# A change to a kernel

A Trainium2 kernel in raw Bass. Each change is traced through the code before it is run; then its result is given, and at the end why.

## The inputs

From the reference program:

~~~python
D_MODEL = 2048
BATCH = 1
SEQ = 512
DEPTH = 1
DEC_BATCH = 8
DEC_SEQ = 8
PAST_LEN = 4096
PAGE_SIZE = 128
CONV_DIM = D_MODEL
CONV_WIDTH = 3
GLA_HEADS = 4
GLA_DK_TOT = D_MODEL // 2
GLA_DV_TOT = D_MODEL
GLA_DK = GLA_DK_TOT // GLA_HEADS
GLA_DV = GLA_DV_TOT // GLA_HEADS
GLA_RANK = 16
GLA_TAU = 16.0
GLA_CHUNK = 64
NORM_EPS = 1e-6
SPLITS = (D_MODEL, D_MODEL, CONV_DIM, CONV_DIM, CONV_DIM, CONV_DIM,
          GLA_DK_TOT, GLA_DK_TOT, GLA_DV_TOT, GLA_DV_TOT, GLA_RANK)
IN_WIDTH = 2 * D_MODEL + 4 * CONV_DIM + 2 * GLA_DK_TOT + 2 * GLA_DV_TOT + GLA_RANK
kernel_name = "hybrid_shortconv_gla_step"
_drawn_inputs = setup_inputs
def setup_inputs(seed: int = 0) -> dict:
    key = jax.random.key(seed)
    ks = jax.random.split(key, 16)
    f32 = jnp.float32
    x_prompt = jax.random.normal(ks[0], (BATCH, SEQ, D_MODEL), f32)
    x_sample = jax.random.normal(ks[1], (DEC_BATCH, DEC_SEQ, D_MODEL), f32)
    state_conv = jax.random.normal(ks[2], (DEPTH, DEC_BATCH, CONV_WIDTH - 1, CONV_DIM), f32)
    state_gla = 0.5 * jax.random.normal(ks[3], (DEPTH, DEC_BATCH, GLA_HEADS, GLA_DK, GLA_DV), f32)
    norm_g = 1.0 + 0.02 * jax.random.normal(ks[4], (DEPTH, D_MODEL), f32)
    w_in = jax.random.normal(ks[5], (DEPTH, D_MODEL, IN_WIDTH), f32) * D_MODEL ** -0.5
    conv_w = jax.random.normal(ks[6], (DEPTH, CONV_WIDTH, CONV_DIM), f32) * CONV_WIDTH ** -0.5
    w_alpha2 = jax.random.normal(ks[7], (DEPTH, GLA_RANK, GLA_DK_TOT), f32) * GLA_RANK ** -0.5
    b_alpha = 0.01 * jax.random.normal(ks[8], (DEPTH, GLA_DK_TOT), f32)
    gla_norm_g = 1.0 + 0.02 * jax.random.normal(ks[9], (DEPTH, GLA_DV), f32)
    w_branch_a = jax.random.normal(ks[10], (DEPTH, CONV_DIM, D_MODEL), f32) * CONV_DIM ** -0.5
    w_branch_b = jax.random.normal(ks[11], (DEPTH, GLA_DV_TOT, D_MODEL), f32) * GLA_DV_TOT ** -0.5
    w_out = jax.random.normal(ks[12], (DEPTH, D_MODEL, D_MODEL), f32) * D_MODEL ** -0.5
    final_norm_g = 1.0 + 0.02 * jax.random.normal(ks[13], (D_MODEL,), f32)
    return {"x_prompt": x_prompt, "x_sample": x_sample, "state_conv": state_conv,
            "state_gla": state_gla, "norm_g": norm_g, "w_in": w_in, "conv_w": conv_w,
            "w_alpha2": w_alpha2, "b_alpha": b_alpha, "gla_norm_g": gla_norm_g,
            "w_branch_a": w_branch_a, "w_branch_b": w_branch_b, "w_out": w_out,
            "final_norm_g": final_norm_g}
def setup_inputs(seed=0):
    import zlib
    import numpy as np
    out = dict(_drawn_inputs(seed))
    spreads = {}
    factors = {'b_alpha': 8.0, 'gla_norm_g': 8.0, 'final_norm_g': 2.773}
    for name, (base, spread) in spreads.items():
        noise = np.random.default_rng([zlib.crc32(name.encode()), seed]).standard_normal(out[name].shape)
        drawn = base * np.exp(spread * noise) if base else spread * noise
        out[name] = __import__('jax').numpy.asarray(drawn.astype(out[name].dtype))
    for name, factor in factors.items():
        out[name] = (out[name] * factor).astype(out[name].dtype)
    return out
~~~

## The kernel

This version passes the check below. Parts that the changes do not touch are left out, as marked.

~~~python
from contextlib import ExitStack
import concourse.bass as bass
from concourse import mybir
ALU = mybir.AluOpType
ACT = mybir.ActivationFunctionType
AX_X = mybir.AxisListType.X
F32 = mybir.dt.float32
F32R = mybir.dt.float32r
U8 = mybir.dt.uint8
P = 128
EPS = 1e-6
TAU = 16.0
LEVELS = [64, 32, 16, 8, 4, 2, 1]
NLEVEL = len(LEVELS) + 1
STEPS = (["q"] * 2 + ["k"] * 2 + ["v"] * 4 + ["conv_c", "conv_x", "conv_b", "conv_g"] * 4
         + ["gla_gate"] * 4 + ["gate_a"] * 4 + ["gate_b"] * 4)
NSTEP = len(STEPS)
LAST_READER = {"q": "act", "k": "act", "v": "act", "conv_c": "act", "gate_a": "act", "gate_b": "act",
               "conv_x": "dve", "conv_b": "dve", "conv_g": "dve", "gla_gate": "dve"}
def hybrid_kernel(nc, x_prompt, x_sample, state_conv, state_gla, norm_g, w_in, conv_w, w_alpha2,
                  b_alpha, gla_norm_g, w_branch_a, w_branch_b, w_out, final_norm_g,
                  const_f32,
                  y_prompt, y_sample, new_conv_prompt, new_gla_prompt, new_conv_sample, new_gla_sample):
    D = x_prompt.shape[2]
    TP = x_prompt.shape[1]
    NS, LS = x_sample.shape[0], x_sample.shape[1]
    TS = NS * LS
    T = TP + TS
    H, DK, DV = state_gla.shape[2:]
    RANK = w_alpha2.shape[1]
    KT = D // P
    NT = TP // P
    KK, VV = DK // P, DV // P
    CH = KT // H
    UNIT = KT * P
    SCALED_BY_DVE, SCALED_BY_ACT = (0, 1, 2), (3, 4)
    HALF = T // 2
    LAST = T - P
    S0 = P - TS
    NB = NT + NS
# ... lines 41 to 53 left out
    za_d = nc.dram_tensor("za_d", [KT, P, 2, T], F32R, kind="Internal").ap()
    zb_d = nc.dram_tensor("zb_d", [KT, P, 2, T], F32R, kind="Internal").ap()
    gate_d = nc.dram_tensor("gate_d", [2, KT, P, T], F32, kind="Internal").ap()
    ma_d = nc.dram_tensor("ma_d", [KT, P, T], F32, kind="Internal").ap()
    ctx = ExitStack()
    with ctx:
# ... lines 60 to 62 left out
        ctx.enter_context(nc.sbuf_tensor("arena", [P, arena_bytes // 4], F32))
        size = {F32: 4, F32R: 4, U8: 1}
        cursor = {"at": base}
        def put(name, shape, dt):
            t = nc.alloc_sbuf_tensor_at(name, shape, dt, offset=cursor["at"])
            n = size[dt]
            for s in shape[1:]:
                n *= s
            cursor["at"] += (n + 31) // 32 * 32
            return t
        raw = [put(f"raw{n}", [P, UNIT], F32) for n in range(2)]
        w_hi = [put(f"w_hi{n}", [P, UNIT], F32R) for n in range(2)]
        w_lo = [put(f"w_lo{n}", [P, UNIT], F32R) for n in range(2)]
# ... lines 76 to 78 left out
        stat = put("stat", [P, 64], F32)
        eps = put("eps", [P, 1], F32)
# ... lines 81 to 84 left out
        act_y = put("act_y", [P, KT, 2, T], F32R)
        y_end = cursor["at"]
        g_at = cursor["at"]
        act_x = put("act_x", [P, KT, 2, T], F32R)
# ... lines 89 to 94 left out
        x_rows = put("x_rows", [P, NT + 1, D], F32)
        vec_rows = put("vec_rows", [P, P], F32)
        conv_rows = put("conv_rows", [2 * NS, D], F32)
        g_rows = put("g_rows", [P, D], F32)
# ... lines 99 to 114 left out
        rstd = put("rstd", [P, P], F32)
# ... lines 116 to 119 left out
        lr_t = put("lr_t", [P, T], F32)
# ... lines 121 to 127 left out
        acc = [ctx.enter_context(nc.psum_tensor(f"acc{n}", [P, 1024], F32)) for n in range(2)]
        bank = ctx.enter_context(nc.psum_tensor("bank", [P, 4, 512], F32))
        A0 = 512 - HALF
        cbal, cconv, cgla = 0, 8, 8 + 3 * KT
        NVEC = cgla + VV
        G4 = 4
        NXT = (NT + 1) * (KT // G4)
        S = {}
        def sem(name):
            S[name] = ctx.enter_context(nc.semaphore(name))
            return S[name]
        const_in, ident_in, g_in = sem("const_in"), sem("ident_in"), sem("g_in")
        x_in = [sem(f"x_in{n}") for n in range(NT + 1)]
        raw_in = [sem(f"raw_in{n}") for n in range(2)]
        lr_zero = sem("lr_zero")
        hi_ready, lo_ready, unit_done = sem("hi_ready"), sem("lo_ready"), sem("unit_done")
        act_freed, dve_freed = sem("act_freed"), sem("dve_freed")
        act_self, dve_self, passed = sem("act_self"), sem("dve_self"), sem("passed")
        sq_done, ms_ready, rms_in, x_scaled, vec_t, vec_ready, cst_t, cst_ready = (
            sem(n) for n in ("sq_done", "ms_ready", "rms_in", "x_scaled", "vec_t", "vec_ready", "cst_t", "cst_ready"))
        xt_done, h_hi, h_lo = sem("xt_done"), sem("h_hi"), sem("h_lo")
        w2_in, logits, abs_done, neg_part, soft_part, cum_ready = (
            sem(n) for n in ("w2_in", "logits", "abs_done", "neg_part", "soft_part", "cum_ready"))
# ... lines 151 to 158 left out
        st_out = [sem(f"st_out{n}") for n in range(2)]
        inter_saved, chunk_mm, chunk_sq, chunk_state, sp_out = (
            sem(n) for n in ("inter_saved", "chunk_mm", "chunk_sq", "chunk_state", "sp_out"))
        ssq_ready, mean_mm, rms_ready, o_ready = sem("ssq_ready"), sem("mean_mm"), sem("rms_ready"), sem("o_ready")
        cg_sig, z_f32, z_hi, z_out = (
            sem(n) for n in ("cg_sig", "z_f32", "z_hi", "z_out"))
        tail_ready, tail_turned, tail_saved, tail_out = (
            sem(n) for n in ("tail_ready", "tail_turned", "tail_saved", "tail_out"))
        gate_out = [sem(f"gate_out{n}") for n in range(2)]
        xa_in, yb_in = sem("xa_in"), sem("yb_in")
# ... lines 169 to 175 left out
        START = 1
        block = ctx.enter_context(nc.Block())
        U_BODY = 1
        U_A = U_BODY + H * NSTEP
        U_B = U_A + KT
        U_O = U_B + KT
        U_END = U_O + KT
        act_upto = [sum(LAST_READER.get(k) == "act" for k in STEPS[:s + 1]) for s in range(NSTEP)]
        dve_upto = [sum(LAST_READER.get(k) == "dve" for k in STEPS[:s + 1]) for s in range(NSTEP)]
        ACT_PER, DVE_PER = act_upto[-1], dve_upto[-1]
        ACT0 = 1
        def wait_turn(eng, s, value):
            eng.wait_ge(s, value)
            eng.sem_inc(passed, 1)
        def load_unit(sp, u, src, par):
            if not isinstance(u, int) or u >= 2:
                wait_turn(sp, lo_ready, u - 1 + START)
            k, c = src.shape[1], src.shape[2]
            sp.dma_start(raw[par][:, :].rearrange("p (k c) -> p k c", k=k), src).then_inc(raw_in[par], 16)
        def round_hi(act, u, par, turns):
            act.wait_ge(raw_in[par], 16 * turns)
            if not isinstance(u, int) or u >= 2:
                act.wait_ge(unit_done, u - 1 + START)
            nc.scalar.activation(w_hi[par][:, :], raw[par][:, :], ACT.Copy).then_inc(hi_ready, 1)
        def subtract_lo(dve, u, par):
            dve.wait_ge(hi_ready, u + 1)
            nc.vector.tensor_tensor(w_lo[par][:, :], raw[par][:, :], w_hi[par][:, :].bitcast(F32),
                                    ALU.subtract).then_inc(lo_ready, 1)
        PASSES = ((0, 0), (0, 1), (1, 0))
        def channel_unit(pe, u, par, x, last_tile=None):
            pe.wait_ge(lo_ready, u + 1 + START)
            out = acc[par]
            for k in range(KT):
                if last_tile and k == KT - 1:
                    pe.wait_ge(*last_tile)
                for n, (a, b) in enumerate(PASSES):
                    w = (w_hi, w_lo)[a][par][:, k * P:(k + 1) * P]
                    for j in range(2):
                        mm = nc.tensor.matmul(out[:, A0 + j * HALF:A0 + (j + 1) * HALF], w,
                                              x[:, k, b, j * HALF:(j + 1) * HALF],
                                              start=(k == 0 and n == 0), stop=(k == KT - 1 and n == 2))
            mm.then_inc(unit_done, 1)
        def par_of(s):
            return (U_BODY + s) % 2
        def turns_of(i, u_lit, per):
            return (per // 2) * i + (u_lit // 2 + 1)
        @block.sync
        def _(sp):
            sp.dma_start(ident[:, :], const_f32[:, 0:P]).then_inc(ident_in, 16)
            for t in range(NT):
                sp.dma_start(x_rows[:, t, :], x_prompt[0, t * P:(t + 1) * P, :]).then_inc(x_in[t], 16)
            sp.dma_start(x_rows[0:TS, NT, :], xs_rows).then_inc(x_in[NT], 16)
            sp.wait_ge(lr_zero, 1)
            sp.dma_start(raw[0][:, :].rearrange("p (k c) -> p k c", k=KT)[:, :, 0:RANK],
                         w_in_k[:, :, c_lr:c_lr + RANK]).then_inc(raw_in[0], 16)
            def step_src(i, s):
                kind = STEPS[s]
                n = s - STEPS.index(kind)
                if kind in ("q", "k"):
                    c = (c_q if kind == "q" else c_k) + n * P + i * DK
                    return w_in_k[:, :, bass.ds(c, P)]
                if kind == "v":
                    return w_in_k[:, :, bass.ds(i * DV + (c_v + n * P), P)]
                if kind.startswith("conv"):
                    n //= 4
                c0 = {"conv_c": c_cc, "conv_x": c_cx, "conv_b": c_cb, "conv_g": c_cg,
                      "gla_gate": c_gg, "gate_a": c_ga, "gate_b": c_gb}[kind]
                return w_in_k[:, :, bass.ds(i * (CH * P) + (c0 + n * P), P)]
            with sp.Fori(0, H) as i:
                for s in range(NSTEP):
                    load_unit(sp, i * NSTEP + (U_BODY + s), step_src(i, s), par_of(s))
            for u0, w in ((U_A, w_a_k), (U_B, w_b_k), (U_O, w_o_k)):
                with sp.Fori(0, KT // 2) as i:
                    for n in range(2):
                        load_unit(sp, i * 2 + (u0 + n), w[:, :, bass.ds(i * (2 * P) + n * P, P)], (u0 + n) % 2)
            for t in SCALED_BY_DVE:
                sp.wait_ge(y_dve, SCALED_BY_DVE.index(t) + 1)
                sp.dma_start(y_prompt[0, t * P:(t + 1) * P, :], resid[:, t, :]).then_inc(y_out_sp, 16)
            sp.wait_ge(y_out_sp, 16 * len(SCALED_BY_DVE))
        @block.gpsimd
        def _(pool):
            nc.gpsimd.memset(raw[0][:, :], 0.0).then_inc(lr_zero, 1)
            pool.dma_start(g_rows[:, :], norm_g[0].partition_broadcast(P)).then_inc(g_in, 16)
            pool.dma_start(vec_rows[cbal:cbal + 8, :], b_alpha[0].rearrange("(k p) -> k p", p=P)).then_inc(const_in, 16)
            pool.dma_start(vec_rows[cconv:cconv + 3 * KT, :],
                           conv_w[0].rearrange("j (k p) -> (j k) p", p=P)).then_inc(const_in, 16)
# ... lines 262 to 269 left out
            pool.wait_ge(xt_done, NXT)
            pool.wait_ge(vec_ready, 1)
            pool.wait_ge(cst_ready, 1)
            def head(i, last):
                pool.dma_start(w2h[:, :], w_alpha2[0, :, bass.ds(i * DK, DK)]).then_inc(w2_in, 16)
                def load_state(j):
                    if j >= 2:
                        wait_turn(pool, st_out[j % 2], i * (8 * NS) + 16 * (j // 2))
                    pool.dma_start(states[:, j % 2, :, :],
                                   state_gla[0, j, bass.ds(i, 1), :, :].rearrange("h (k p) v -> p (h k) v", p=P)
                                   ).then_inc(st_in[j % 2], 16)
                def wait_z(m):
                    step = STEPS.index("conv_g") + 4 * m if m < 4 else STEPS.index("gla_gate") + m - 4
                    wait_turn(pool, dve_freed, i * DVE_PER + dve_upto[step] + START)
                load_state(0)
                load_state(1)
                for j in range(NS):
                    wait_turn(pool, seq_upd, i * NS + (j + 1))
                    pool.dma_start(new_gla_sample[0, j, bass.ds(i, 1), :, :].rearrange("h (k p) v -> p (h k) v", p=P),
                                   states[:, j % 2, :, :]).then_inc(st_out[j % 2], 16)
                    if j + 2 < NS:
                        load_state(j + 2)
                    if j in (2, 6):
                        n = j // 4
                        wait_z(n)
                        pool.dma_start(za_d[bass.ds(i * CH + n, 1)].rearrange("k p h t -> p (k h) t"),
                                       z_tile[:, :, :]).then_inc(z_out, 16)
                for n in (2, 3):
                    wait_z(n)
                    pool.dma_start(za_d[bass.ds(i * CH + n, 1)].rearrange("k p h t -> p (k h) t"),
                                   z_tile[:, :, :]).then_inc(z_out, 16)
                    if n == 2:
                        wait_turn(pool, chunk_state, i * NT + NT)
                        pool.dma_start(new_gla_prompt[0, 0, bass.ds(i, 1), :, :].rearrange("h (k p) v -> p (h k) v", p=P),
                                       s_prompt[:, :, :]).then_inc(sp_out, 16)
                for n in range(4):
                    wait_z(4 + n)
                    pool.dma_start(zb_d[bass.ds(i * CH + n, 1)].rearrange("k p h t -> p (k h) t"),
                                   z_tile[:, :, :]).then_inc(z_out, 16)
                    if n == 0:
                        wait_turn(pool, tail_saved, i + 1)
                        pool.dma_start(new_conv_prompt[0, 0, :, bass.ds(i * (CH * P), CH * P)],
                                       mix_tile[0:2, 0, 0:CH * P]).then_inc(tail_out, 16)
                        pool.dma_start(new_conv_sample[0, :, :, bass.ds(i * (CH * P), CH * P)].rearrange("s r d -> (s r) d"),
                                       mix_tile[2:2 + 2 * NS, 0, 0:CH * P]).then_inc(tail_out, 16)
                for n in range(8):
                    wait_turn(pool, act_freed, i * ACT_PER + (ACT0 + act_upto[STEPS.index("gate_a") + n]) + START)
                    pool.dma_start(gate_d[n // 4, bass.ds(i * CH + n % 4, 1)].rearrange("k p t -> p (k t)"),
                                   gate_tile[:, n % 2, :]).then_inc(gate_out[n % 2], 16)
                    if n == 0:
                        wait_turn(pool, z_out, i * 128 + 128)
                        wait_turn(pool, sp_out, i * 16 + 16)
                        wait_turn(pool, tail_out, i * 32 + 32)
                        wait_turn(pool, st_out[0], i * (8 * NS) + 8 * NS)
                        wait_turn(pool, st_out[1], i * (8 * NS) + 8 * NS)
                        if last:
                            pool.dma_start(act_x[:, :, :, :].rearrange("p k h t -> p k (h t)"),
                                           za_d.rearrange("k p h t -> p k (h t)")).then_inc(xa_in, 16)
                wait_turn(pool, gate_out[0], i * 64 + 64)
                wait_turn(pool, gate_out[1], i * 64 + 64)
            with pool.Fori(0, H - 1) as i:
                head(i, False)
            head(H - 1, True)
            pool.wait_ge(unit_done, U_A + START)
            pool.dma_start(act_y[:, :, :, :].rearrange("p k h t -> p k (h t)"),
                           zb_d.rearrange("k p h t -> p k (h t)")).then_inc(yb_in, 16)
            for n in range(2):
                pool.dma_start(gate_tile[:, n, :], gate_d[0, n]).then_inc(gate_in[n], 16)
            with pool.Fori(0, KT // 2) as i:
# ... lines 339 to 343 left out
                    pool.dma_start(gate_tile[:, n, :],
                                   gate_d.rearrange("g k p t -> (g k) p t")[bass.ds(i * 2 + (n + 2), 1)]
                                   .rearrange("k p t -> p (k t)")).then_inc(gate_in[n], 16)
            for n in range(2):
                pool.wait_ge(ma_out[n], 16 * (KT // 2))
                pool.dma_start(mix_tile[:, n, :], ma_d[n]).then_inc(ma_in[n], 16)
            def next_b(i, n):
                wait_turn(pool, mix_lo, i * 2 + (n + 1))
                pool.dma_start(mix_tile[:, n, :], ma_d[bass.ds(i * 2 + (n + 2), 1)].rearrange("k p t -> p (k t)")
                               ).then_inc(ma_in[n], 16)
                pool.dma_start(gate_tile[:, n, :], gate_d[1, bass.ds(i * 2 + (n + 2), 1)].rearrange("k p t -> p (k t)")
                               ).then_inc(gate_in[n], 16)
            with pool.Fori(0, KT // 2 - 1) as i:
                for n in range(2):
                    next_b(i, n)
            pool.wait_ge(unit_done, U_O + START)
            for t in range(NT):
                pool.dma_start(resid[:, t, :], x_prompt[0, t * P:(t + 1) * P, :]).then_inc(resid_in, 16)
            pool.dma_start(resid[0:S0, NT, :], x_prompt[0, LAST:TP, :]).then_inc(resid_in, 16)
            pool.dma_start(resid[S0:P, NT, :], xs_rows).then_inc(resid_in, 16)
            pool.dma_start(gfin[:, :], final_norm_g.partition_broadcast(P)).then_inc(resid_in, 16)
# ... lines 365 to 371 left out
        def queries(tokens, l):
            if l == len(LEVELS):
                return tokens
            B = LEVELS[l]
            return tokens.rearrange("p (c n) -> p c n", n=2 * B)[:, :, B:2 * B]
        def prompt_blocks(t, n):
            return t[:, :, 0:TP].rearrange("p k (c n) -> p k c n", n=n)
        def sample_blocks(t, n):
            return t[:, :, TP:T].rearrange("p k (c n) -> p k c n", n=n)
        @block.scalar
        def _(act):
            A = nc.scalar.activation
            act.sem_inc(act_freed, START)
            def row_root(t):
                n = P if t < NT else TS
                act.wait_ge(x_in[t], 16)
                if t:
                    act.wait_ge(sq_done, t)
                A(bank[0:n, :, :].rearrange("p b c -> p (b c)"), x_rows[0:n, t, :], ACT.Square,
                  accum_out=stat[0:n, t:t + 1]).then_inc(sq_done, 1)
                act.wait_ge(ms_ready, t + 1)
                A(stat[0:n, 16 + t:17 + t], stat[0:n, 8 + t:9 + t], ACT.Sqrt).then_inc(rms_in, 1)
            row_root(0)
            for t in range(NT + 1):
                if t < NT:
                    row_root(t + 1)
                n = P if t < NT else TS
                for g in range(KT // G4):
                    act.wait_ge(xt_done, t * (KT // G4) + g + 1)
                    A(act_y[:, g * G4:(g + 1) * G4, 0, t * P:t * P + n],
                      acc[g // 2][:, g % 2 * 512:g % 2 * 512 + G4 * n].rearrange("p (k t) -> p k t", k=G4),
                      ACT.Copy).then_inc(h_hi, 1)
            round_hi(act, 0, 0, 1)
            act.wait_ge(unit_done, 1 + START)
            round_hi(act, 1, 1, 1)
            A(lr_t[:, :], acc[0][:, A0:A0 + T], ACT.Copy).then_inc(act_freed, 1)
            with act.Fori(0, H) as i:
                for s, kind in enumerate(STEPS):
                    n = s - STEPS.index(kind)
# ... lines 411 to 413 left out
                    out = acc[par][:, A0:A0 + T]
                    act.wait_ge(unit_done, i * NSTEP + (U_BODY + s + 1) + START)
                    if kind == "q":
                        A(qk[:, 0, n, :], out, ACT.Copy, scale=DK ** -0.5).then_inc(act_freed, 1)
                    if kind == "k":
                        A(qk[:, 1, n, :], out, ACT.Copy).then_inc(act_freed, 1)
                    if kind == "v":
                        if n < 2:
# ... lines 422 to 474 left out
                    if 8 <= s < 8 + len(LEVELS):
                        l = s - 8
                        act.wait_ge(lvl_diff, i * len(LEVELS) + (l + 1))
                        for half, sign in ((0, -1), (1, 1)):
                            B = LEVELS[l]
# ... lines 480 to 484 left out
                    if s == 16:
                        act.wait_ge(seq_mm, i * NS + NS)
                        act.wait_ge(lvl_merged, i * NLEVEL + NLEVEL)
                        A(o_t[:, :, TP:T], bank[:, 2, 0:VV * TS].rearrange("p (v t) -> p v t", v=VV),
                          ACT.Copy).then_inc(inter_saved, 1)
                    if 17 <= s < 17 + NT:
                        c = s - 17
                        act.wait_ge(chunk_mm, i * (NT + 1) + (c + 1))
                        ap = bank[:, 2, :].rearrange("p (v t) -> p v t", v=VV)
                        if c:
                            act.wait_ge(ssq_ready, i * (NT + 1) + c)
                        A(dec[:, 0, 0:512].rearrange("p (v t) -> p v t", v=VV), ap, ACT.Square)
                        A(o_t[:, :, c * P:(c + 1) * P], ap, ACT.Copy).then_inc(chunk_sq, 1)
                    if 18 <= s <= 18 + NT:
                        c = s - 18
                        w = P if c < NT else TS
                        act.wait_ge(mean_mm, i * (NT + 1) + (c + 1))
                        A(rstd[:, 0:w], bank[:, 3, 0:w], ACT.Sqrt, bias=eps[:, :]).then_inc(rms_ready, 1)
                    if kind == "gate_b" and n == 0:
                        act.wait_ge(z_out, i * 128 + 128)
                    if s == 24:
                        act.wait_ge(tail_turned, i + 1)
                        A(mix_tile[0:2 * NS + 2, 0, 0:CH * P], bank[0:2 * NS + 2, 0, :], ACT.Copy).then_inc(tail_saved, 1)
            with act.Fori(0, KT // 2) as i:
                for n in range(2):
# ... lines 510 to 518 left out
            def squares(m):
                act.wait_ge(out_sum, m + 1 + START)
                if not isinstance(m, int) or m >= 1:
                    act.wait_ge(squared, m)
                for t in range(NT + 1):
                    ins = A(mix_tile[:, :, :].rearrange("p a t -> p (a t)")[:, t * P:(t + 1) * P],
                            resid[:, t, bass.ds(m * P, P)], ACT.Square,
                            accum_out=parts[:, bass.ds(m * (NT + 1) + t, 1)])
                ins.then_inc(squared, 1)
            def out_tiles(i, first, last):
                for n in range(2):
                    u1 = U_O + n + 1
                    if not (last and n == 1):
                        round_hi(act, i * 2 + u1, u1 % 2, turns_of(i, u1, 2))
                    act.wait_ge(unit_done, i * 2 + u1 + START)
                    if not first:
                        act.wait_ge(out_turned, i * 2 + (n - 1))
                    A(gate_tile[:, n, :], acc[(U_O + n) % 2][:, A0:A0 + T], ACT.Copy).then_inc(act_freed, 1)
                    if not (first and n == 0):
                        squares(i * 2 + (n - 1))
# ... lines 539 to 543 left out
            act.wait_ge(mean_sq, 1)
            A(stat[:, 16:16 + NT + 1], stat[:, 8:8 + NT + 1], ACT.Sqrt).then_inc(rms_out, 1)
            act.wait_ge(y_rstd, 1)
            act.wait_ge(weighted, KT)
            for t in SCALED_BY_ACT:
                A(resid[:, t, :], resid[:, t, :], ACT.Copy, scale=stat[:, 24 + t:25 + t]).then_inc(y_act, 1)
        @block.tensor
        def _(pe):
            pe.sem_inc(unit_done, START)
            pe.wait_ge(ident_in, 16)
            for t in range(NT + 1):
                n = P if t < NT else TS
                pe.wait_ge(x_scaled, t + 1)
                for g in range(KT // G4):
                    if t:
# ... lines 559 to 562 left out
                                                 x_rows[0:n, t, (g * G4 + k) * P:(g * G4 + k + 1) * P],
                                                 ident[0:n, 0:n])
                    tr.then_inc(xt_done, 1)
            pe.wait_ge(const_in, 16 * 7)
            nc.tensor.transpose(bank[:, 0, 0:NVEC], vec_rows[0:NVEC, :], ident[0:NVEC, 0:NVEC]).then_inc(vec_t, 1)
            for k in range(KT):
                tr = nc.tensor.transpose(bank[:, 1, k * 2 * NS:(k + 1) * 2 * NS], conv_rows[:, k * P:(k + 1) * P],
                                         ident[0:2 * NS, 0:2 * NS])
            tr.then_inc(cst_t, 1)
            pe.wait_ge(h_lo, NXT)
            channel_unit(pe, 0, 0, act_y)
            with pe.Fori(0, H) as i:
                for s, kind in enumerate(STEPS):
                    u, par = i * NSTEP + (U_BODY + s), par_of(s)
# ... lines 577 to 581 left out
                    if LAST_READER[STEPS[k2]] == "act":
                        pe.wait_ge(act_freed, i * ACT_PER + (ACT0 + act_upto[k2] - back * ACT_PER) + START)
                    else:
                        pe.wait_ge(dve_freed, i * DVE_PER + (dve_upto[k2] - back * DVE_PER) + START)
# ... lines 586 to 658 left out
                    if 17 <= s <= 17 + NT:
# ... lines 660 to 678 left out
                        else:
                            for v in range(VV):
                                mm = nc.tensor.matmul(bank[:, 2, v * TS:(v + 1) * TS],
                                                      v_rows[S0:P, NT, v * P:(v + 1) * P], scores[S0:P, TP:T],
                                                      start=True, stop=True)
                        mm.then_inc(chunk_mm, 1)
                    if 18 <= s <= 18 + NT:
                        c = s - 18
                        w = P if c < NT else TS
                        pe.wait_ge(ssq_ready, i * (NT + 1) + (c + 1))
                        if c:
                            pe.wait_ge(o_ready, i * (NT + 1) + c)
                        nc.tensor.matmul(bank[:, 3, 0:w], mean_w[:, :], ssq[:, 0:w], start=True, stop=True
                                         ).then_inc(mean_mm, 1)
                    if s == 24:
                        pe.wait_ge(tail_ready, i * CH + CH)
                        for c in range(CH):
                            tr = nc.tensor.transpose(bank[0:2 * NS + 2, 0, c * P:(c + 1) * P],
                                                     conv_tail[:, c, :], ident[:, :])
                        tr.then_inc(tail_turned, 1)
            pe.wait_ge(xa_in, 16)
            with pe.Fori(0, KT // 2) as i:
                for n in range(2):
                    pe.wait_ge(act_freed, ACT0 + H * ACT_PER + START)
                    if n == 0:
                        pe.wait_ge(dve_freed, i * 2 + (H * DVE_PER - 1) + START)
                    else:
                        pe.wait_ge(dve_freed, i * 2 + H * DVE_PER + START)
                    channel_unit(pe, i * 2 + (U_A + n), (U_A + n) % 2, act_x)
            pe.wait_ge(yb_in, 16)
            with pe.Fori(0, KT // 2) as i:
                for n in range(2):
                    pe.wait_ge(dve_freed, i * 2 + (H * DVE_PER + KT + n - 1) + START)
                    channel_unit(pe, i * 2 + (U_B + n), (U_B + n) % 2, act_y)
            def turn_out(m, n, unordered):
                pe.wait_ge(act_freed, m + (ACT0 + H * ACT_PER + 1) + START)
                if unordered:
                    pe.wait_ge(out_sum, m - 1 + START)
                for c in range(NT + 1):
                    t0 = c * P if c < NT else LAST
                    b, o = 2 * n + c // 4, c % 4 * P
                    tr = nc.tensor.transpose(bank[:, b, o:o + P], gate_tile[:, n, t0:t0 + P], ident[:, :])
                tr.then_inc(out_turned, 1)
            def out_tiles(i, first):
                for n in range(2):
                    u = i * 2 + (U_O + n)
                    if first:
                        pe.wait_ge(dve_freed, H * DVE_PER + 2 * KT - 1 + n + START)
                        channel_unit(pe, u, (U_O + n) % 2, act_x, (mix_lo, KT))
                    else:
                        pe.wait_ge(act_freed, i * 2 + (ACT0 + H * ACT_PER + n - 1) + START)
                        channel_unit(pe, u, (U_O + n) % 2, act_x)
                    if not (first and n == 0):
                        turn_out(i * 2 + (n - 1), 1 - n, not first)
# ... lines 733 to 737 left out
        def _(dve):
            V = nc.vector
            for sm in (lo_ready, dve_freed, out_sum):
                dve.sem_inc(sm, START)
            V.memset(eps[:, :], EPS)
            count = [0]
            base = [0]
            def link(ins):
                count[0] += 1
                ins.then_inc(dve_self, 1)
                dve.wait_ge(dve_self, base[0] + count[0])
            def refined(root, ms, eps_ap, one, two):
                link(V.reciprocal(one, root))
                if eps_ap is None:
                    link(V.tensor_tensor(two, ms, one, ALU.mult))
                else:
                    link(V.scalar_tensor_tensor(out=two, in0=ms, scalar=eps_ap, in1=one, op0=ALU.add, op1=ALU.mult))
                link(V.tensor_tensor(two, two, one, ALU.mult))
                link(V.tensor_scalar(two, two, -0.5, 1.5, ALU.mult, ALU.add))
                link(V.tensor_tensor(one, one, two, ALU.mult))
            V.memset(mean_w[:, :], 1.0 / DV)
            def scale_rows(t):
                n = P if t < NT else TS
                dve.wait_ge(sq_done, t + 1)
                V.tensor_scalar(stat[0:n, 8 + t:9 + t], stat[0:n, t:t + 1], 1.0 / D, EPS, ALU.mult, ALU.add
                                ).then_inc(ms_ready, 1)
                dve.wait_ge(rms_in, t + 1)
                refined(stat[0:n, 16 + t:17 + t], stat[0:n, 8 + t:9 + t], None, stat[0:n, 24 + t:25 + t],
                        stat[0:n, 32 + t:33 + t])
                if t == 0:
                    dve.wait_ge(g_in, 16)
                V.scalar_tensor_tensor(out=x_rows[0:n, t, :], in0=x_rows[0:n, t, :], scalar=stat[0:n, 24 + t:25 + t],
                                       in1=g_rows[0:n, :], op0=ALU.mult, op1=ALU.mult).then_inc(x_scaled, 1)
            scale_rows(0)
            for t in range(NT + 1):
                if t < NT:
                    scale_rows(t + 1)
                n = P if t < NT else TS
                for g in range(KT // G4):
                    dve.wait_ge(h_hi, t * (KT // G4) + g + 1)
                    hk = act_y[:, g * G4:(g + 1) * G4, :, t * P:t * P + n]
# ... lines 779 to 782 left out
            V.tensor_copy(masks[:, :, :].rearrange("p l t -> p (l t)"),
                          mix_tile[:, :, :].rearrange("p a t -> p (a t)")[:, 0:NLEVEL * P])
            dve.wait_ge(vec_t, 1)
            V.tensor_copy(cvec[:, 0:NVEC], bank[:, 0, 0:NVEC]).then_inc(vec_ready, 1)
            dve.wait_ge(cst_t, 1)
            V.tensor_copy(conv_state[:, :, :].rearrange("p k r -> p (k r)"), bank[:, 1, 0:KT * 2 * NS]
                          ).then_inc(cst_ready, 1)
            SELF0 = count[0]
            subtract_lo(dve, 0, 0)
            subtract_lo(dve, 1, 1)
            SELF_PER = 56
            with dve.Fori(0, H) as i:
                count[0] = 0
                base[0] = i * SELF_PER + SELF0
                def level_diff(l):
                    B = LEVELS[l]
                    ins = None
                    for view, ok in ((prompt_blocks, True), (sample_blocks, 2 * B <= LS)):
                        if ok:
                            c = view(cum, 2 * B)
                            for kk in range(KK):
                                ref = c[:, kk, :, B - 1:B].to_broadcast(list(c[:, kk].shape))
                                ins = V.tensor_tensor(view(dec, 2 * B)[:, kk], c[:, kk], ref, ALU.subtract)
                    ins.then_inc(lvl_diff, 1)
                def level_mult(l):
                    B = LEVELS[l]
                    tt = T if 2 * B <= LS else TP
                    dve.wait_ge(lvl_exp, i * len(LEVELS) + (l + 1))
                    for half, src in ((0, 1), (1, 0)):
                        for kk in range(KK):
                            a = dec[:, kk, 0:tt].rearrange("p (c n) -> p c n", n=2 * B)[:, :, half * B:(half + 1) * B]
                            b = qk[:, src, kk, 0:tt].rearrange("p (c n) -> p c n", n=2 * B)[:, :, half * B:(half + 1) * B]
                            ins = V.tensor_tensor(a, a, b, ALU.mult)
                    ins.then_inc(lvl_ready, 1)
                for s, kind in enumerate(STEPS):
# ... lines 818 to 954 left out
                    if 17 <= s <= 17 + NT:
# ... lines 956 to 975 left out
                            sq = dec[:, 0, 0:VV * TS].rearrange("p (v t) -> p v t", v=VV)
                            link(V.tensor_tensor(sq, o_s, o_s, ALU.mult))
                        if c:
                            dve.wait_ge(rms_ready, i * (NT + 1) + c)
                            norm = c - 1
                            refined(rstd[:, :], bank[:, 3, 0:P], eps[:, :], rstd[:, :], nsq[:, :])
                            for v in range(VV):
                                ov = o_t[:, v, norm * P:(norm + 1) * P]
                                ins = V.tensor_tensor(ov, ov, rstd[:, :], ALU.mult)
                            ins.then_inc(o_ready, 1)
                        V.tensor_reduce(ssq[:, 0:w], sq.rearrange("p v t -> p t v"), AX_X, ALU.add).then_inc(ssq_ready, 1)
                    if s == 18 + NT:
                        dve.wait_ge(rms_ready, i * (NT + 1) + (NT + 1))
                        refined(rstd[:, 0:TS], bank[:, 3, 0:TS], eps[:, :], rstd[:, 0:TS], nsq[:, 0:TS])
                        for v in range(VV):
                            ov = o_t[:, v, TP:T]
                            ins = V.tensor_tensor(ov, ov, rstd[:, 0:TS], ALU.mult)
                        ins.then_inc(o_ready, 1)
                        dve.wait_ge(o_ready, i * (NT + 1) + (NT + 1))
                dve.wait_ge(sp_out, i * 16 + 16)
                assert count[0] == SELF_PER, count[0]
            with dve.Fori(0, KT // 2) as i:
                for n in range(2):
                    u1 = U_A + n + 1
                    subtract_lo(dve, i * 2 + u1, u1 % 2)
                    dve.wait_ge(unit_done, i * 2 + u1 + START)
                    dve.wait_ge(gate_in[n], i * 16 + 16)
                    V.tensor_tensor(mix_tile[:, n, :], gate_tile[:, n, :], acc[(U_A + n) % 2][:, A0:A0 + T], ALU.mult
# ... lines 1004 to 1018 left out
            def add_turned(m, n):
                dve.wait_ge(out_turned, m + 1)
                two = bank[:, 2 * n:2 * n + 2, :].rearrange("p b c -> p (b c)")
                dst = resid[:, :, bass.ds(m * P, P)]
                V.tensor_tensor(dst, dst, two[:, 0:(NT + 1) * P].rearrange("p (t c) -> p t c", c=P), ALU.add
                                ).then_inc(out_sum, 1)
            def weight(m):
                dve.wait_ge(squared, m + 1)
                dst = resid[:, :, bass.ds(m * P, P)]
                g = gfin[:, bass.ds(m * P, P)].rearrange("p (o c) -> p o c", o=1).to_broadcast([P, NT + 1, P])
                V.tensor_tensor(dst, dst, g, ALU.mult).then_inc(weighted, 1)
            def out_tiles(i, first, last):
                for n in range(2):
                    u1 = U_O + n + 1
                    if not (last and n == 1):
                        subtract_lo(dve, i * 2 + u1, u1 % 2)
                    if first and n == 1:
                        dve.wait_ge(resid_in, 16 * (NT + 3))
                    if not (first and n == 0):
                        add_turned(i * 2 + (n - 1), 1 - n)
                    if not first:
                        weight(i * 2 + (n - 2))
# ... lines 1041 to 1060 left out
_INS = ["x_prompt", "x_sample", "state_conv", "state_gla", "norm_g", "w_in", "conv_w", "w_alpha2", "b_alpha",
# ... lines 1062 to 1076 left out
def kernel(**inputs):
# ... lines 1078 to 1083 left out
    for name in _INS:
        a = _np.ascontiguousarray(inputs[name])
        arrays[f"in_{name}"] = a
        args.append(nc.dram_tensor(f"in_{name}", a.shape, _mybir.dt.from_np(a.dtype), kind="ExternalInput").ap())
# ... lines 1088 to 1091 left out
    args.append(nc.dram_tensor("in_const_f32", a.shape, _mybir.dt.float32, kind="ExternalInput").ap())
# ... lines 1093 to 1095 left out
    for n, shape in enumerate(outs):
        args.append(nc.dram_tensor(f"out_{n}", shape, _mybir.dt.float32, kind="ExternalOutput").ap())
# ... lines 1098 to 1101 left out
~~~

## The check

Each version is built for the chip and then run in the instruction-level simulator with its race detector on. The run must end, and the outputs must be finite and agree with the reference within bounds. A version can fail by a data race, a semaphore race, a deadlock, NaN or inf, wrong values, a read of memory that it has not written, or a refusal by the build. The simulator fills memory that was never written with NaN and refuses most reads of bytes that still belong to an earlier tile.

## Change 1, to the kernel above

~~~diff
--- before.py
+++ after.py
@@ -33,6 +33,7 @@
     KK, VV = DK // P, DV // P
     CH = KT // H
     UNIT = KT * P
+    XA_STEP = 3
     SCALED_BY_DVE, SCALED_BY_ACT = (0, 1, 2), (3, 4)
     HALF = T // 2
     LAST = T - P
@@ -143,8 +144,8 @@
         hi_ready, lo_ready, unit_done = sem("hi_ready"), sem("lo_ready"), sem("unit_done")
         act_freed, dve_freed = sem("act_freed"), sem("dve_freed")
         act_self, dve_self, passed = sem("act_self"), sem("dve_self"), sem("passed")
-        sq_done, ms_ready, rms_in, x_scaled, vec_t, vec_ready, cst_t, cst_ready = (
-            sem(n) for n in ("sq_done", "ms_ready", "rms_in", "x_scaled", "vec_t", "vec_ready", "cst_t", "cst_ready"))
+        sq_done, eps_set, rms_in, x_scaled, vec_t, vec_ready, cst_t, cst_ready = (
+            sem(n) for n in ("sq_done", "eps_set", "rms_in", "x_scaled", "vec_t", "vec_ready", "cst_t", "cst_ready"))
         xt_done, h_hi, h_lo = sem("xt_done"), sem("h_hi"), sem("h_lo")
         w2_in, logits, abs_done, neg_part, soft_part, cum_ready = (
             sem(n) for n in ("w2_in", "logits", "abs_done", "neg_part", "soft_part", "cum_ready"))
@@ -159,7 +160,7 @@
         st_out = [sem(f"st_out{n}") for n in range(2)]
         inter_saved, chunk_mm, chunk_sq, chunk_state, sp_out = (
             sem(n) for n in ("inter_saved", "chunk_mm", "chunk_sq", "chunk_state", "sp_out"))
-        ssq_ready, mean_mm, rms_ready, o_ready = sem("ssq_ready"), sem("mean_mm"), sem("rms_ready"), sem("o_ready")
+        ssq_ready, mean_mm, reps_set, o_ready = sem("ssq_ready"), sem("mean_mm"), sem("reps_set"), sem("o_ready")
         cg_sig, z_f32, z_hi, z_out = (
             sem(n) for n in ("cg_sig", "z_f32", "z_hi", "z_out"))
         tail_ready, tail_turned, tail_saved, tail_out = (
@@ -222,7 +223,9 @@
         @block.sync
         def _(sp):
             sp.dma_start(ident[:, :], const_f32[:, 0:P]).then_inc(ident_in, 16)
-            for t in range(NT):
+            sp.dma_start(x_rows[:, 0, :], x_prompt[0, 0:P, :]).then_inc(x_in[0], 16)
+            sp.dma_start(g_rows[:, :], norm_g[0].partition_broadcast(P)).then_inc(g_in, 16)
+            for t in range(1, NT):
                 sp.dma_start(x_rows[:, t, :], x_prompt[0, t * P:(t + 1) * P, :]).then_inc(x_in[t], 16)
             sp.dma_start(x_rows[0:TS, NT, :], xs_rows).then_inc(x_in[NT], 16)
             sp.wait_ge(lr_zero, 1)
@@ -255,7 +258,6 @@
         @block.gpsimd
         def _(pool):
             nc.gpsimd.memset(raw[0][:, :], 0.0).then_inc(lr_zero, 1)
-            pool.dma_start(g_rows[:, :], norm_g[0].partition_broadcast(P)).then_inc(g_in, 16)
             pool.dma_start(vec_rows[cbal:cbal + 8, :], b_alpha[0].rearrange("(k p) -> k p", p=P)).then_inc(const_in, 16)
             pool.dma_start(vec_rows[cconv:cconv + 3 * KT, :],
                            conv_w[0].rearrange("j (k p) -> (j k) p", p=P)).then_inc(const_in, 16)
@@ -322,17 +324,16 @@
                         wait_turn(pool, tail_out, i * 32 + 32)
                         wait_turn(pool, st_out[0], i * (8 * NS) + 8 * NS)
                         wait_turn(pool, st_out[1], i * (8 * NS) + 8 * NS)
-                        if last:
-                            pool.dma_start(act_x[:, :, :, :].rearrange("p k h t -> p k (h t)"),
-                                           za_d.rearrange("k p h t -> p k (h t)")).then_inc(xa_in, 16)
+                    if last and XA_STEP * n < KT:
+                        k0, k1 = XA_STEP * n, min(XA_STEP * (n + 1), KT)
+                        pool.dma_start(act_x[:, k0:k1, :, :].rearrange("p k h t -> p k (h t)"),
+                                       za_d[k0:k1].rearrange("k p h t -> p k (h t)")).then_inc(xa_in, 16)
                 wait_turn(pool, gate_out[0], i * 64 + 64)
                 wait_turn(pool, gate_out[1], i * 64 + 64)
             with pool.Fori(0, H - 1) as i:
                 head(i, False)
             head(H - 1, True)
             pool.wait_ge(unit_done, U_A + START)
-            pool.dma_start(act_y[:, :, :, :].rearrange("p k h t -> p k (h t)"),
-                           zb_d.rearrange("k p h t -> p k (h t)")).then_inc(yb_in, 16)
             for n in range(2):
                 pool.dma_start(gate_tile[:, n, :], gate_d[0, n]).then_inc(gate_in[n], 16)
             with pool.Fori(0, KT // 2) as i:
@@ -344,6 +345,9 @@
                     pool.dma_start(gate_tile[:, n, :],
                                    gate_d.rearrange("g k p t -> (g k) p t")[bass.ds(i * 2 + (n + 2), 1)]
                                    .rearrange("k p t -> p (k t)")).then_inc(gate_in[n], 16)
+                    if n == 0:
+                        pool.dma_start(act_y[:, bass.ds(i * 2, 2), :, :].rearrange("p k h t -> p k (h t)"),
+                                       zb_d[bass.ds(i * 2, 2)].rearrange("k p h t -> p k (h t)")).then_inc(yb_in, 16)
             for n in range(2):
                 pool.wait_ge(ma_out[n], 16 * (KT // 2))
                 pool.dma_start(mix_tile[:, n, :], ma_d[n]).then_inc(ma_in[n], 16)
@@ -387,24 +391,28 @@
                 act.wait_ge(x_in[t], 16)
                 if t:
                     act.wait_ge(sq_done, t)
-                A(bank[0:n, :, :].rearrange("p b c -> p (b c)"), x_rows[0:n, t, :], ACT.Square,
+                A(w_lo[1][0:n, :], x_rows[0:n, t, :], ACT.Square,
                   accum_out=stat[0:n, t:t + 1]).then_inc(sq_done, 1)
-                act.wait_ge(ms_ready, t + 1)
-                A(stat[0:n, 16 + t:17 + t], stat[0:n, 8 + t:9 + t], ACT.Sqrt).then_inc(rms_in, 1)
+                act.wait_ge(sq_done, t + 1)
+                A(stat[0:n, 16 + t:17 + t], stat[0:n, t:t + 1], ACT.Sqrt, bias=eps[0:n, :], scale=1.0 / D
+                  ).then_inc(rms_in, 1)
+            act.wait_ge(eps_set, 1)
             row_root(0)
+            row_root(1)
+            round_hi(act, 0, 0, 1)
             for t in range(NT + 1):
-                if t < NT:
-                    row_root(t + 1)
+                if t + 2 <= NT:
+                    row_root(t + 2)
                 n = P if t < NT else TS
                 for g in range(KT // G4):
                     act.wait_ge(xt_done, t * (KT // G4) + g + 1)
                     A(act_y[:, g * G4:(g + 1) * G4, 0, t * P:t * P + n],
                       acc[g // 2][:, g % 2 * 512:g % 2 * 512 + G4 * n].rearrange("p (k t) -> p k t", k=G4),
                       ACT.Copy).then_inc(h_hi, 1)
-            round_hi(act, 0, 0, 1)
+            round_hi(act, 1, 1, 1)
             act.wait_ge(unit_done, 1 + START)
-            round_hi(act, 1, 1, 1)
-            A(lr_t[:, :], acc[0][:, A0:A0 + T], ACT.Copy).then_inc(act_freed, 1)
+            A(lr_t[:, 0:TP], bank[:, 2, :], ACT.Copy)
+            A(lr_t[:, TP:T], bank[:, 3, 0:TS], ACT.Copy).then_inc(act_freed, 1)
             with act.Fori(0, H) as i:
                 for s, kind in enumerate(STEPS):
                     n = s - STEPS.index(kind)
@@ -499,7 +507,7 @@
                         c = s - 18
                         w = P if c < NT else TS
                         act.wait_ge(mean_mm, i * (NT + 1) + (c + 1))
-                        A(rstd[:, 0:w], bank[:, 3, 0:w], ACT.Sqrt, bias=eps[:, :]).then_inc(rms_ready, 1)
+                        A(rstd[:, 0:w], bank[:, 3, 0:w], ACT.Sqrt, bias=eps[:, :]).then_inc(reps_set, 1)
                     if kind == "gate_b" and n == 0:
                         act.wait_ge(z_out, i * 128 + 128)
                     if s == 24:
@@ -551,6 +559,15 @@
         def _(pe):
             pe.sem_inc(unit_done, START)
             pe.wait_ge(ident_in, 16)
+            def forget_code(t):
+                n = P if t < NT else TS
+                for k in range(KT):
+                    for m, (a, b) in enumerate(PASSES):
+                        mm = nc.tensor.matmul(bank[:, 2 + t // NT, t % NT * P:t % NT * P + n],
+                                              (w_hi, w_lo)[a][0][:, k * P:(k + 1) * P],
+                                              act_y[:, k, b, t * P:t * P + n],
+                                              start=(k == 0 and m == 0), stop=(k == KT - 1 and m == 2))
+                return mm
             for t in range(NT + 1):
                 n = P if t < NT else TS
                 pe.wait_ge(x_scaled, t + 1)
@@ -563,6 +580,10 @@
                                                  x_rows[0:n, t, (g * G4 + k) * P:(g * G4 + k + 1) * P],
                                                  ident[0:n, 0:n])
                     tr.then_inc(xt_done, 1)
+                if t == 1:
+                    pe.wait_ge(lo_ready, 1 + START)
+                if t:
+                    forget_code(t - 1)
             pe.wait_ge(const_in, 16 * 7)
             nc.tensor.transpose(bank[:, 0, 0:NVEC], vec_rows[0:NVEC, :], ident[0:NVEC, 0:NVEC]).then_inc(vec_t, 1)
             for k in range(KT):
@@ -570,7 +591,7 @@
                                          ident[0:2 * NS, 0:2 * NS])
             tr.then_inc(cst_t, 1)
             pe.wait_ge(h_lo, NXT)
-            channel_unit(pe, 0, 0, act_y)
+            forget_code(NT).then_inc(unit_done, 1)
             with pe.Fori(0, H) as i:
                 for s, kind in enumerate(STEPS):
                     u, par = i * NSTEP + (U_BODY + s), par_of(s)
@@ -696,7 +717,7 @@
                             tr = nc.tensor.transpose(bank[0:2 * NS + 2, 0, c * P:(c + 1) * P],
                                                      conv_tail[:, c, :], ident[:, :])
                         tr.then_inc(tail_turned, 1)
-            pe.wait_ge(xa_in, 16)
+            pe.wait_ge(xa_in, 16 * -(-KT // XA_STEP))
             with pe.Fori(0, KT // 2) as i:
                 for n in range(2):
                     pe.wait_ge(act_freed, ACT0 + H * ACT_PER + START)
@@ -705,7 +726,7 @@
                     else:
                         pe.wait_ge(dve_freed, i * 2 + H * DVE_PER + START)
                     channel_unit(pe, i * 2 + (U_A + n), (U_A + n) % 2, act_x)
-            pe.wait_ge(yb_in, 16)
+            pe.wait_ge(yb_in, 16 * (KT // 2))
             with pe.Fori(0, KT // 2) as i:
                 for n in range(2):
                     pe.wait_ge(dve_freed, i * 2 + (H * DVE_PER + KT + n - 1) + START)
@@ -739,7 +760,7 @@
             V = nc.vector
             for sm in (lo_ready, dve_freed, out_sum):
                 dve.sem_inc(sm, START)
-            V.memset(eps[:, :], EPS)
+            V.memset(eps[:, :], EPS).then_inc(eps_set, 1)
             count = [0]
             base = [0]
             def link(ins):
@@ -758,10 +779,8 @@
             V.memset(mean_w[:, :], 1.0 / DV)
             def scale_rows(t):
                 n = P if t < NT else TS
-                dve.wait_ge(sq_done, t + 1)
-                V.tensor_scalar(stat[0:n, 8 + t:9 + t], stat[0:n, t:t + 1], 1.0 / D, EPS, ALU.mult, ALU.add
-                                ).then_inc(ms_ready, 1)
                 dve.wait_ge(rms_in, t + 1)
+                link(V.tensor_scalar(stat[0:n, 8 + t:9 + t], stat[0:n, t:t + 1], 1.0 / D, EPS, ALU.mult, ALU.add))
                 refined(stat[0:n, 16 + t:17 + t], stat[0:n, 8 + t:9 + t], None, stat[0:n, 24 + t:25 + t],
                         stat[0:n, 32 + t:33 + t])
                 if t == 0:
@@ -772,6 +791,8 @@
             for t in range(NT + 1):
                 if t < NT:
                     scale_rows(t + 1)
+                if t == 0:
+                    subtract_lo(dve, 0, 0)
                 n = P if t < NT else TS
                 for g in range(KT // G4):
                     dve.wait_ge(h_hi, t * (KT // G4) + g + 1)
@@ -788,7 +809,6 @@
             V.tensor_copy(conv_state[:, :, :].rearrange("p k r -> p (k r)"), bank[:, 1, 0:KT * 2 * NS]
                           ).then_inc(cst_ready, 1)
             SELF0 = count[0]
-            subtract_lo(dve, 0, 0)
             subtract_lo(dve, 1, 1)
             SELF_PER = 56
             with dve.Fori(0, H) as i:
@@ -976,7 +996,7 @@
                             sq = dec[:, 0, 0:VV * TS].rearrange("p (v t) -> p v t", v=VV)
                             link(V.tensor_tensor(sq, o_s, o_s, ALU.mult))
                         if c:
-                            dve.wait_ge(rms_ready, i * (NT + 1) + c)
+                            dve.wait_ge(reps_set, i * (NT + 1) + c)
                             norm = c - 1
                             refined(rstd[:, :], bank[:, 3, 0:P], eps[:, :], rstd[:, :], nsq[:, :])
                             for v in range(VV):
@@ -985,7 +1005,7 @@
                             ins.then_inc(o_ready, 1)
                         V.tensor_reduce(ssq[:, 0:w], sq.rearrange("p v t -> p t v"), AX_X, ALU.add).then_inc(ssq_ready, 1)
                     if s == 18 + NT:
-                        dve.wait_ge(rms_ready, i * (NT + 1) + (NT + 1))
+                        dve.wait_ge(reps_set, i * (NT + 1) + (NT + 1))
                         refined(rstd[:, 0:TS], bank[:, 3, 0:TS], eps[:, :], rstd[:, 0:TS], nsq[:, 0:TS])
                         for v in range(VV):
                             ov = o_t[:, v, TP:T]
~~~

### Trace

1. Hunks in order.
 a. `XA_STEP = 3` is added.
 b. `ms_ready` is replaced by `eps_set`, and `rms_ready` becomes `reps_set`.
 c. The `g_rows` load moves from the pool queue to the sync queue, behind `x_rows[:, 0, :]`.
 d. In the last head, one `act_x` load becomes several on `xa_in`.
 e. One `act_y` load becomes several inside the pool's `KT // 2` loop, on `yb_in`.
 f. `row_root` writes its squares to `w_lo[1]` and takes the root from `stat[t]` with bias `eps`; two rows run ahead.
 g. `round_hi` of units 0 and 1 moves earlier.
 h. `lr_t` is read from `bank` 2 and 3.
 i. PE gets `forget_code` in place of `channel_unit(pe, 0, ...)`.
 j. The `xa_in` and `yb_in` waits get new counts.
 k. DVE: the `eps` memset increments; `scale_rows` links its mean square; `subtract_lo(dve, 0, 0)` moves up.

2. Constants: TP=512, TS=64, T=576, KT=16, NT=4, H=4, HALF=288, A0=224, UNIT=2048, NXT=20. PSUM: each `acc` is 4096 bytes, two banks; `bank` is four banks. All eight are in use, and `bank` 2 and 3 are separate from both `acc`.

3. Names. `reps_set` is declared where `rms_ready` was; the printed increment (ACT, after Sqrt) and both DVE waits use it, with unchanged values. `eps_set` is incremented once by the memset and waited for at 1 once. No printed line still names `ms_ready` or `rms_ready`.

4. `g_rows`: could DVE read it early? It waits `dve.wait_ge(g_in, 16)` in `scale_rows(0)`, and exactly one DMA increments `g_in`. The pool's `const_in` total of `16 * 7` never counted this load. `x_in[0]` and `x_in[1..3]` still receive 16 each. Closed.

5. Squares in `w_lo[1]`. The tile is [128, 2048] F32R and D=2048, so the shape matches; ACT already writes F32R in `round_hi`. Row t waits `sq_done` ≥ t before overwriting the previous scratch. The next writer is `subtract_lo(dve, 1, 1)`, which waits `hi_ready` ≥ 2. That increment belongs to `round_hi(act, 1, 1, 1)`, issued after the whole row loop on ACT, a strict FIFO by the Trainium skill's TensorE page; moreover each square's completion was waited for through `sq_done`. PE reads `w_lo[1]` only after `lo_ready`. Nobody reads the squares themselves.

6. The root. Square's accumulator goes to `stat[0:n, t:t+1]`; Sqrt reads it after `act.wait_ge(sq_done, t + 1)`, so the same-engine dependency has a wait. `eps` is written before `eps_set`. With scale 1/D the value is sqrt(sum/D + 1e-6), equal to the old root. On DVE the `sq_done` wait is gone, but `rms_in` ≥ t+1 comes from the Sqrt, which started after `sq_done` t+1. `stat[8+t]` is written through `link` before `refined` reads it. The in-place scaling of `x_rows[t]` follows `rms_in`, hence the square's read. Each row has 6 links, 30 in all; `SELF0 = count[0]` picks that up, and `SELF_PER` counts only the body. Closed.

7. Does the new prologue order hang? ACT: root(0), root(1), round_hi(0), root(2), then copies of tile 0. `round_hi(0)` needs `raw_in[0]` 16, from the sync DMA after `lr_zero`; neither needs PE. DVE: scale(0), scale(1), `subtract_lo(0)`, then tile 0's low parts. `lo_ready` becomes 1+1=2. PE: tile 0 transposes after `x_scaled` 1; tile 1 transposes; then `wait_ge(lo_ready, 2)`, which DVE reaches before handling any `h_hi`. Middle: t=2 needs `x_scaled` 3, which DVE issues in its t=1 trip with `rms_in` 3 from root(2), which ACT did in its t=0 trip. Last: root(4) is done at ACT's t=2, and scale(4) at DVE's t=3. No cycle.

8. Does `forget_code(t-1)` read `act_y` before it is complete? It sits after all four groups of tile t. The transposes of tile t, group g reuse the `acc` bank of tile t-1, group g. The guard under `if t:` is in left-out lines 559 to 562, so its exact form is not visible; a guard there must cover both readers of that bank, and if it is `h_lo` ≥ (t-1)*4+g+1 then after g=3 all of tile t-1 is complete, hi and lo. `subtract` of the low part follows `h_hi`, so hi is covered too. Tile 4 has the printed `pe.wait_ge(h_lo, NXT)`. Later ACT and DVE writes address other token columns. This closes subject to the unseen guard.

9. PSUM in `forget_code`. t=0..3 give bank 2, columns 0,128,256,384; t=4 gives bank 3, columns 0:64. Each group is 48 matmuls, completed before the next starts. A `start` clears the bank's bits but not data, by the Trainium skill's PSUM page, so tiles 0 to 2 keep their sums. No two groups are open at once. Transposes to banks 0 and 1 between t=3 and t=4 touch neither. Squares no longer write `bank`, so no ACT writer collides.

10. Readout. `act.wait_ge(unit_done, 1 + START)` is 2: START plus the one increment of `forget_code(NT)`, on the last PE instruction; matmuls complete in order. The two copies cover columns 0:512 and 512:576 of `lr_t`, and the second increments `act_freed` once as before. Is bank 2 or 3 overwritten first? At s=1 the printed formula with a two-unit look-back gives `act_freed` ≥ ACT0+0+START=2, the readout; s=0 writes `acc[1]`. The logits read `lr_t` and so need that wait anyway; their lines are left out. ACT strict FIFO orders the first copy before the second's completion.

11. Buffers of unit 0. `w_hi[0]` is rewritten by unit 2's `round_hi` after `unit_done` 2; `w_lo[0]` follows `hi_ready` 3. `raw[0]` is refilled at `lo_ready` ≥ 2, after DVE has read it. `round_hi(1)` ahead of the unit_done wait writes only `w_hi[1]`, untouched so far, and `raw_in[1]` 16 comes from unit 1's load, gated by `lo_ready` ≥ 1. `raw[0]` columns beyond RANK are zero, so `lr_t` is written on all 128 rows.

12. `act_x` pieces: n=0..5 give 0:3, 3:6, 6:9, 9:12, 12:15, 15:16. Six DMAs, 96; the wait is 16*6=96. At n=0 the piece follows `z_out` 512, `sp_out`, `tail_out` and both `st_out` waits; later pieces come later still. The earliest overlay write is therefore no earlier than the old one.

13. `act_y` pieces: i=0..7 load 2i and 2i+1, covering 16 tiles; `yb_in` reaches 128, and PE waits 128 before the B units. Overwrite hazard: `pool.wait_ge(unit_done, U_A + START)` precedes the loop, and the A units use `act_x`. Source: `z_out` ≥ 512 covers all `zb_d` writes. Can pool block before i=7? Its waits, in left-out lines 339 to 343, free `gate_tile` as A units progress, and A units do not need `yb_in`. The destination partition is dim 0; its dynamic step is along the free dimension.

14. Weighing: the riskiest new access is `act_y[:, k, b, ...]` in `forget_code(t - 1)`, which rests on the partly unseen bank-reuse wait before tile t's transposes, and on `h_lo` NXT for the last tile. No printed line shows a fault; counts, banks and buffer lifetimes agree. The forecast is a pass.

Verdict before the run: it passes the check (chance of passing: 87 in 100).

### Result

The version passed the check.

## Why change 1 passed

A near version deadlocked:

~~~text
DeadlockException: Deadlock detected!
simulate(): machine quiescent with 57 timeline(s) still parked — deadlock:
  core 0 I-1097: parked on SemWait { wait: SyncWait { sync_type: semaphore, id: 120, ant_name: Some("ms_ready"), wait_mode: sem_ge_imm, wait_value: Some(3), wait_reg: None }, receive_overhead_ns: 8 }
  core 0 I-138: parked on SemWait { wait: SyncWait { sync_type: semaphore, id: 112, ant_name: Some("lo_ready"), wait_mode: sem_ge_reg, wait_value: None, wait_reg: Some("SP_tmp_135") }, receive_overhead_ns: 0 }
[cut]
~~~

From that version to this one (the hunks that bear on the fault; 4 others are left out):

~~~diff
--- before.py
+++ after.py
@@ -145,6 +145,6 @@
         act_freed, dve_freed = sem("act_freed"), sem("dve_freed")
         act_self, dve_self, passed = sem("act_self"), sem("dve_self"), sem("passed")
-        sq_done, ms_ready, rms_in, x_scaled, vec_t, vec_ready, cst_t, cst_ready = (
-            sem(n) for n in ("sq_done", "ms_ready", "rms_in", "x_scaled", "vec_t", "vec_ready", "cst_t", "cst_ready"))
+        sq_done, eps_set, rms_in, x_scaled, vec_t, vec_ready, cst_t, cst_ready = (
+            sem(n) for n in ("sq_done", "eps_set", "rms_in", "x_scaled", "vec_t", "vec_ready", "cst_t", "cst_ready"))
         xt_done, h_hi, h_lo = sem("xt_done"), sem("h_hi"), sem("h_lo")
         w2_in, logits, abs_done, neg_part, soft_part, cum_ready = (
@@ -394,6 +394,8 @@
                 A(w_lo[1][0:n, :], x_rows[0:n, t, :], ACT.Square,
                   accum_out=stat[0:n, t:t + 1]).then_inc(sq_done, 1)
-                act.wait_ge(ms_ready, t + 1)
-                A(stat[0:n, 16 + t:17 + t], stat[0:n, 8 + t:9 + t], ACT.Sqrt).then_inc(rms_in, 1)
+                act.wait_ge(sq_done, t + 1)
+                A(stat[0:n, 16 + t:17 + t], stat[0:n, t:t + 1], ACT.Sqrt, bias=eps[0:n, :], scale=1.0 / D
+                  ).then_inc(rms_in, 1)
+            act.wait_ge(eps_set, 1)
             row_root(0)
             row_root(1)
@@ -759,5 +761,5 @@
             for sm in (lo_ready, dve_freed, out_sum):
                 dve.sem_inc(sm, START)
-            V.memset(eps[:, :], EPS)
+            V.memset(eps[:, :], EPS).then_inc(eps_set, 1)
             count = [0]
             base = [0]
@@ -778,8 +780,6 @@
             def scale_rows(t):
                 n = P if t < NT else TS
-                dve.wait_ge(sq_done, t + 1)
-                V.tensor_scalar(stat[0:n, 8 + t:9 + t], stat[0:n, t:t + 1], 1.0 / D, EPS, ALU.mult, ALU.add
-                                ).then_inc(ms_ready, 1)
                 dve.wait_ge(rms_in, t + 1)
+                link(V.tensor_scalar(stat[0:n, 8 + t:9 + t], stat[0:n, t:t + 1], 1.0 / D, EPS, ALU.mult, ALU.add))
                 refined(stat[0:n, 16 + t:17 + t], stat[0:n, 8 + t:9 + t], None, stat[0:n, 24 + t:25 + t],
                         stat[0:n, 32 + t:33 + t])
~~~

The place where this could most easily have broken is the row look-ahead. ACT now issues `row_root(0)`, `row_root(1)`, `round_hi(act, 0, 0, 1)` and then `row_root(t + 2)` before copying tile t. DVE still issues `scale_rows(t + 1)` before tile t's `h_hi` waits.

In the near version, the root in `row_root(2)` waited for `ms_ready` 3. DVE produces that value only in `scale_rows(2)`, in its second trip, behind tile 0's `h_hi` waits. ACT makes those `h_hi` increments only after `row_root(2)`. That is a closed cycle, and the message prints `ms_ready` at wait value 3 for I-1097. The SP wait on `lo_ready` (I-138) is likely downstream; its value sits in a register.

Here the root waits only for ACT's own square, `act.wait_ge(sq_done, t + 1)`, and reads the sum with `bias=eps[0:n, :], scale=1.0 / D`. After `eps_set`, no root needs DVE, so the cycle is gone. DVE rebuilds the mean square with a `link` after `rms_in`.

The older passing kernel also had the `ms_ready` wait. It ran only one row ahead, so `scale_rows(t + 1)` came in DVE's matching trip before `h_hi`. The deciding rule is in-order issue on each engine queue, from the skill pages, applied to the code's order of waits; the message agrees.

On a chip. No chip run of this version is shown, and a pass in the simulator leaves that open.

The trace in hindsight. Steps 6 and 7 decided it: 6 shows the root depending on `sq_done` and `eps`, and 7 runs the ACT, DVE and PE order for first, middle and last rows. Recounted: 6 links per row and 30 in all, `lo_ready` 2, 48 matmuls per tile, `xa_in` 96, `yb_in` 128.

Steps 8, 10 and 13 rested partly on left-out lines: the transpose guard, the look-back lines and the pool's `gate_tile` waits. The passing run settles these doubts for the simulator only. The trace did not single out the ACT–DVE cycle as the riskiest place; it named the `act_y` read in `forget_code(t - 1)`.

To carry over. When one engine's loop is moved a row further ahead, list what each hoisted instruction waits for and check that the other engine produces it before its own wait on the first engine's later work.
